# A change to a kernel

A Trainium2 kernel in Tile. Each change is traced through the code before it is run; then its result is given, and at the end why.

## The inputs

From the reference program:

~~~python
D_MODEL = 1024
BATCH = 1
SEQ = 256
DEPTH = 2
N_A_LAYERS = DEPTH // 2
N_B_LAYERS = DEPTH - N_A_LAYERS
CONV_WIDTH = 3
D_FF = 2816
N_HEADS = 8
QK_NOPE_DIM = 128
QK_ROPE_DIM = 64
V_HEAD_DIM = 128
Q_LORA_RANK = 512
KV_LORA_RANK = 256
ROPE_THETA = 10000.0
RMS_EPS = 1e-6
Q_BLOCK = 128
DEPTH_2 = 1
GRID_W = 64
CTX_LEN = 256
N_MIXERS = 3
EPS = 1e-6
D_FF_2 = 4 * D_MODEL
N_DIRS = 2
GLA_HEADS = 4
GLA_DK = D_MODEL // 2
GLA_DV = D_MODEL
GLA_HK = GLA_DK // GLA_HEADS
GLA_HV = GLA_DV // GLA_HEADS
GLA_IN = 2 * GLA_DK + 2 * GLA_DV
GLA_GATE_RANK = 16
GLA_TAU = 16.0
GLA_CHUNK = 64
MLSTM_HEADS = 4
MLSTM_INNER = 2 * D_MODEL
MLSTM_HD = MLSTM_INNER // MLSTM_HEADS
MLSTM_QKV_BLOCK = 4
MLSTM_N_BLOCKS = MLSTM_INNER // MLSTM_QKV_BLOCK
MLSTM_CONV = 4
MLSTM_CHUNK = 64
POOL_WINDOWS = (2, 4, 8, 16)
POOL_GROUP = D_MODEL // len(POOL_WINDOWS)
_drawn_inputs = setup_inputs
def setup_inputs(seed=0):
    out = dict(first_inputs(seed))
    for name, value in second_inputs(seed + 1).items():
        if name != "x":
            out[name + "_2"] = value
    return out
def setup_inputs(seed=0):
    import zlib
    import numpy as np
    out = dict(_drawn_inputs(seed))
    spreads = {}
    factors = {'b_mix_norm': 8.0,
     'b_q_norm': 8.0,
     'kv_in_norm': 8.0,
     'kv_norm': 8.0,
     'ffn_norm': 3.268,
     'final_norm': 2.715,
     'ada_b_2': 3.254,
     'norm1_g_2': 6.989,
     'norm2_g_2': 19.681,
     'gla_b_a_2': 6.241,
     'gla_g_head_2': 8.0,
     'final_g_2': 7.732}
    for name, (base, spread) in spreads.items():
        noise = np.random.default_rng([zlib.crc32(name.encode()), seed]).standard_normal(out[name].shape)
        drawn = base * np.exp(spread * noise) if base else spread * noise
        out[name] = jnp.asarray(drawn.astype(out[name].dtype))
    for name, factor in factors.items():
        out[name] = (out[name] * factor).astype(out[name].dtype)
    return out
~~~

## The kernel

This version passes the check below.

~~~python
from contextlib import ExitStack
import concourse.bass as bass
from concourse import mybir
from concourse._compat import with_exitstack
F32 = mybir.dt.float32
F32R = mybir.dt.float32r
I32 = mybir.dt.int32
AF = mybir.ActivationFunctionType
ALU = mybir.AluOpType
AX = mybir.AxisListType
P = 128
T = 256
D = 1024
KD = D // P
FF = 2816
KF = FF // P
HEADS = 8
GH = 4
GC = 64
NC_ = T // GC
EPS = 1e-6
UP_PREFIX = 1
DOWN_PARTS = ((0, 8), (8, 15), (15, 22))
SLOTS = 35
AHEAD = 8
YIELD = 300
RAW = 6
VEC = {}
_n = 0
for _name, _w in (
    ("c", 8), ("c_ctx", 8), ("a_mix_norm", 8), ("a_conv", 24), ("b_mix_norm", 8), ("b_q_norm", 4), ("kv_in_norm", 8),
    ("kv_norm", 2), ("ffn_norm", 16), ("ffn_conv", 264), ("final_norm", 8), ("norm1_g", 8),
    ("norm2_g", 8), ("ada_b", 48), ("gla_b_a", 8), ("gla_g_head", 8), ("final_g", 8),
):
    VEC[_name] = _n
    _n += _w
NVEC = _n
CON = {}
_n = 0
for _name, _w in (("ident", 128), ("zero", 128), ("causal", 128), ("fold", 128), ("cs", 256), ("m0", 128), ("m1", 128)):
    CON[_name] = _n
    _n += _w
NCON = _n
@with_exitstack
def tile_kernel(ctx: ExitStack, tc, ins, out, stop=None):
    nc = tc.nc
    PSUM = bass.MemoryType.PSUM
    cp = ctx.enter_context(tc.tile_pool(name="cp", bufs=1))
    wp = ctx.enter_context(tc.tile_pool(name="wp", bufs=1))
    sp = ctx.enter_context(tc.tile_pool(name="sp", bufs=1))
    pp = ctx.enter_context(tc.tile_pool(name="pp", bufs=1, space=PSUM))
    dve, pe = nc.vector, nc.tensor
    tables = {AF.Sqrt: "sqrt_and_others", AF.Silu: "silu_and_others",
              AF.Exp: "natural_log_exp_and_others", AF.Ln: "natural_log_exp_and_others"}
    group = {"set": None, "now": [], "before": []}
    order_only = mybir.DependencyInfo(mybir.DependencyClass.NoSync, mybir.DependencyReason.DATA)
    def act(out, in_, func, **kw):
        table = tables.get(func)
        if table and table != group["set"]:
            group.update(set=table, now=[], before=group["now"])
            load = nc.scalar.preload_act_table_set(table).ins
            for i in group["before"]:
                tc.add_manual_dep(load, i.name, order_only, reason="table sets")
            group["before"].append(load)
        ins = nc.scalar.activation(out, in_, func, **kw).ins
        if table:
            for i in group["before"]:
                tc.add_manual_dep(ins, i.name, order_only, reason="table sets")
            group["now"].append(ins)
    def slot(name, dtype=F32):
        return sp.tile([P, 4 * T], dtype, tag="s", name=name, bufs=SLOTS)
    def quarters(t):
        return t.rearrange("p (a b) -> p a b", b=T)
    def work(name, n=T):
        return sp.tile([P, n], F32, tag="w", name=name, bufs=12, padded_shape=[P, T])
    def small(name, n=2):
        return sp.tile([P, n], F32, tag="t", name=name, bufs=12, padded_shape=[P, 16])
    def mm_ps(*shape):
        return pp.tile([P] + list(shape or (T,)), F32, tag="mm", name="mm", bufs=6)
    def ax_ps(*shape):
        return pp.tile([P] + list(shape or (T,)), F32, tag="ax", name="ax", bufs=2)
    order = []
    def use(*srcs):
        order.extend(srcs)
    def use_all(name, n):
        use(*[ins[name][u] for u in range(n)])
    def use_ffn(layer):
        use(*[ins["ffn_w_up"][layer, u] for u in range(2 * KF)])
        use(*[ins["ffn_w_down"][layer, m, :, a * P:b * P] for m in range(KD) for a, b in DOWN_PARTS])
    use_all("a_w_in", 24)
    use_all("a_w_out", 8)
    use_ffn(0)
    use_all("w_dkv", 3)
    use_all("b_w_dq", 4)
    use_all("w_ukv", 4)
    use_all("b_w_uq", 8)
    use_all("b_w_o", 8)
    use_ffn(1)
    use(ins["gla_a1"])
    use_all("gla_k", 4)
    stacked = len(order)
    use(ins["gla_a2"])
    use_all("gla_q", 4)
    use_all("gla_v", 8)
    use_all("gla_r", 8)
    use_all("gla_w_o", 8)
    use_all("mlp_w1", 32)
    use(*[ins["mlp_w2"][m, :, j * D:(j + 1) * D] for m in range(KD) for j in range(4)])
    raws, halves = {}, {}
    state = {"load": 0, "split": 0, "use": 0, "ahead": AHEAD}
    def load_to(n):
        while state["load"] < min(n, len(order)):
            i = state["load"]
            raws[i] = wp.tile([P, order[i].shape[-1]], F32, tag="raw", name="raw", bufs=RAW, padded_shape=[P, D])
            nc.sync.dma_start(raws[i], order[i])
            state["load"] += 1
    def split_to(n):
        while state["split"] < min(n, len(order)):
            i = state["split"]
            load_to(i + 1)
            t = raws.pop(i)
            n_ = t.shape[-1]
            hi = slot("hi", F32R)[:, :n_]
            lo = None if i == stacked else slot("lo", F32R)[:, :n_]
            with tc.high_priority(offset=-YIELD):
                act(hi, t, AF.Copy)
                if i == stacked:
                    q = slice(64, 96)
                    dve.tensor_tensor(hi[q], t[q], hi[q].bitcast(F32), op=ALU.subtract)
                else:
                    dve.tensor_tensor(lo, t, hi.bitcast(F32), op=ALU.subtract)
            halves[i] = (hi, lo)
            state["split"] += 1
            load_to(i + 1 + RAW)
    later = []
    def tick():
        due = [e for e in later if e[0] <= 0]
        later[:] = [[n - 1, f] for n, f in later if n > 0]
        for _, f in due:
            f()
    def defer(n, f):
        later.append([n, f])
    def flush():
        while later:
            later.sort(key=lambda e: e[0])
            later.pop(0)[1]()
    def unit():
        i = state["use"]
        state["use"] += 1
        split_to(min(i + state["ahead"], state["split"] + 2) if i < state["split"] else i + 1)
        return halves.pop(i)
    def mm3(ps, w, a, first, last):
        pe.matmul(ps, lhsT=w[0], rhs=a[:, 0], start=first, stop=False)
        pe.matmul(ps, lhsT=w[0], rhs=a[:, 1], start=False, stop=False)
        pe.matmul(ps, lhsT=w[1], rhs=a[:, 0], start=False, stop=last)
    def mm3_tok(ps, w, a, i, first, last):
        ah, al = a[:, 0, i * P:(i + 1) * P], a[:, 1, i * P:(i + 1) * P]
        pe.matmul(ps, lhsT=ah, rhs=w[0], start=first, stop=False)
        pe.matmul(ps, lhsT=al, rhs=w[0], start=False, stop=False)
        pe.matmul(ps, lhsT=ah, rhs=w[1], start=False, stop=last)
    def cols(w, k, n=P):
        return w[0][:, k * n:(k + 1) * n], w[1][:, k * n:(k + 1) * n]
    def project(A, w=None):
        w = w or unit()
        ps = mm_ps()
        for k in range(KD):
            if A[k] is None:
                flush()
            mm3(ps, cols(w, k), A[k], k == 0, k == KD - 1)
        tick()
        return ps
    class Pairs(list):
        def __init__(self, n):
            super().__init__([None] * n)
            self.tiles = {}
        def new(self, k):
            if k // 2 not in self.tiles:
                self.tiles[k // 2] = slot("a", F32R).rearrange("p (k q t) -> p k q t", k=2, q=2)
            self[k] = self.tiles[k // 2][:, k % 2]
            return self[k]
        def scaled(self, k, src, g):
            a = self.new(k)
            act(a[:, 0], src, AF.Copy, scale=g)
            dve.scalar_tensor_tensor(a[:, 1], src, g, a[:, 0].bitcast(F32), op0=ALU.mult, op1=ALU.subtract)
        def split(self, k, src):
            a = self.new(k)
            act(a[:, 0], src, AF.Copy)
            dve.tensor_tensor(a[:, 1], src, a[:, 0].bitcast(F32), op=ALU.subtract)
        def normed(self, k, src, g, r):
            t = work("n")
            dve.scalar_tensor_tensor(t, src, g, r, op0=ALU.mult, op1=ALU.mult)
            self.split(k, t)
        def modulated(self, k, src, g, r, shift):
            t = work("n")
            dve.scalar_tensor_tensor(t, src, g, r, op0=ALU.mult, op1=ALU.mult)
            a = self.new(k)
            act(a[:, 0], t, AF.Identity, bias=shift)
            dve.scalar_tensor_tensor(a[:, 1], t, shift, a[:, 0].bitcast(F32), op0=ALU.add, op1=ALU.subtract)
    vec = cp.tile([P, NVEC], F32, name="vec")
    nc.sync.dma_start(vec[:, :48], ins["vec"][:, :48])
    load_to(1)
    h = []
    for j in range(KD // 2):
        t = cp.tile([P, 2, T], F32, name=f"h{j}")
        nc.sync.dma_start(t, ins["x"][:, 2 * j:2 * j + 2])
        h += [t[:, 0], t[:, 1]]
    load_to(3)
    nc.sync.dma_start(vec[:, 48:], ins["vec"][:, 48:])
    load_to(RAW)
    con = cp.tile([P, NCON], F32, name="con")
    nc.sync.dma_start(con, ins["con"])
    ones = cp.tile([P, T], F32, name="ones")
    nc.gpsimd.memset(ones, 1.0)
    eps = cp.tile([P, 1], F32, name="eps")
    nc.gpsimd.memset(eps, EPS)
    def v(name, i):
        return vec[:, VEC[name] + i:VEC[name] + i + 1]
    def c(name, n=P):
        return con[:, CON[name]:CON[name] + n]
    ident = c("ident")
    class Stats:
        def __init__(self, n):
            self.n, self.acc = n, None
        def add(self, src):
            sq = work("sq")
            act(sq, src, AF.Square)
            if self.acc is None:
                self.acc = sq
            else:
                dve.tensor_tensor(self.acc, self.acc, sq, op=ALU.add)
        def rstd(self):
            ps = ax_ps()
            pe.matmul(ps, lhsT=ones[:, :P], rhs=self.acc, start=True, stop=True)
            sd = work("sd")
            act(sd, ps, AF.Sqrt, scale=1.0 / self.n, bias=eps)
            r = cp.tile([P, T], F32, name="rstd", tag="rstd", bufs=3)
            dve.reciprocal(r, sd)
            return r
    def conv(dst, ps, w0, w1, w2):
        act(dst, ps, AF.Copy, scale=w2)
        dve.scalar_tensor_tensor(dst[:, 1:], ps[:, :T - 1], w1, dst[:, 1:], op0=ALU.mult, op1=ALU.add)
        dve.scalar_tensor_tensor(dst[:, 2:], ps[:, :T - 2], w0, dst[:, 2:], op0=ALU.mult, op1=ALU.add)
    def out_proj(Zs, done, stages=()):
        begun = []
        def advance(e, to):
            m, w, ps, k0 = e
            for k in range(k0, to):
                if Zs[k] is None:
                    flush()
                mm3(ps, cols(w, k), Zs[k], k == 0, k == KD - 1)
            e[3] = max(k0, to)
        for m, (to, fn) in enumerate(stages):
            begun.append([m, unit(), mm_ps(), 0])
            for e in begun:
                advance(e, to)
            tick()
            fn()
        for m in range(KD):
            e = begun[m] if m < len(begun) else [m, unit(), mm_ps(), 0]
            advance(e, KD)
            if m >= len(begun):
                tick()
            defer(0, lambda m=m, ps=e[2]: done(m, ps))
            if m < len(begun):
                tick()
    def close(m, ps, g, st, A):
        dve.tensor_tensor(h[m], ps, h[m], op=ALU.add)
        if g is not None:
            A.scaled(m, h[m], v(*g(m)))
        st.add(h[m])
    def finish():
        flush()
        for k in range(KD):
            nc.sync.dma_start(out[:, k], h[k])
    ada_ps, ada_w, ada_n = {}, {}, [0, 0]
    mod = cp.tile([P, 48, 2], F32, name="mod")
    cz = cp.tile([P, KD, 32], F32, name="cz")
    def ada_load(n):
        while ada_n[0] < min(n, 24):
            u = ada_n[0]
            ada_w[u] = [slot("ada") for _ in range(2)]
            for half in range(2):
                nc.sync.dma_start(ada_w[u][half], ins["ada_w"][2 * u + half])
            ada_n[0] += 1
    def ada_step(ahead=2):
        n = ada_n[1]
        if n >= 24:
            return
        ada_n[1] += 1
        ada_load(n + 1 + ahead)
        g, k = n // 8, n % 8
        if k == 0:
            ada_ps[g] = ax_ps(512)
        ps = ada_ps[g]
        w = ada_w.pop(n)
        for j in range(4):
            pe.matmul(ps[32 * j:32 * j + 32], lhsT=cz[:, k], rhs=w[j // 2][:, (j % 2) * 512:(j % 2 + 1) * 512],
                      start=(k == 0), stop=(k == 7))
        if k == 7:
            rows = slot("rows")[:, :512]
            act(rows, ps, AF.Copy)
            def turn():
                pt = ax_ps(4, P)
                for s in range(4):
                    pe.transpose(pt[:, s], rows[:, s * P:(s + 1) * P], ident)
                b = vec[:, VEC["ada_b"] + 16 * g:VEC["ada_b"] + 16 * g + 16].rearrange("p (j s) -> p j s", s=4)
                src = pt.rearrange("p s (j q) -> p j s q", q=32)
                dst = mod[:, 16 * g:16 * g + 16].rearrange("p (j s) q -> p j s q", s=4)
                for q in range(2):
                    dve.tensor_tensor(dst[:, :, :, q], src[:, :, :, q], b, op=ALU.add)
            defer(1, turn)
    nc.gpsimd.memset(cz, 0.0)
    act(cz[:, :, 0], vec[:, VEC["c"]:VEC["c"] + KD], AF.Silu)
    act(cz[:, :, 1], vec[:, VEC["c_ctx"]:VEC["c_ctx"] + KD], AF.Silu)
    A, st = Pairs(KD), Stats(D)
    split_to(1)
    for k in range(KD):
        A.scaled(k, h[k], v("a_mix_norm", k))
    split_to(2)
    for k in range(KD):
        st.add(h[k])
    Z = Pairs(KD)
    for f in range(KD):
        pc = project(A)
        if f == 0:
            r = st.rstd()
            r2 = cp.tile([P, T], F32, name="r2")
            dve.tensor_tensor(r2, r, r, op=ALU.mult)
        ct = work("ct")
        dve.tensor_tensor(ct, pc, r2, op=ALU.mult)
        ph = project(A)
        pr = work("pr")
        dve.tensor_tensor(pr, ph, ct, op=ALU.mult)
        y = work("y")
        conv(y, pr, v("a_conv", f), v("a_conv", 8 + f), v("a_conv", 16 + f))
        dve.tensor_tensor(y, y, r, op=ALU.mult)
        if f == 0:
            ada_load(2)
        pb = project(A)
        def gate(f=f, pb=pb, y=y):
            dve.tensor_tensor(y, pb, y, op=ALU.mult)
            Z.split(f, y)
        defer(0, gate)
        if f > 0:
            ada_step()
    st, A = Stats(D), Pairs(KD)
    out_proj(Z, lambda m, ps: close(m, ps, lambda m: ("ffn_norm", m), st, A))
    if stop == "mixA":
        return finish()
    def ffn(layer, A, st, done, side=lambda n: None):
        B, Y = Pairs(KD), Pairs(KF)
        r = None
        for f in range(KF):
            gu = []
            for j in range(2):
                ps = project(A if f < UP_PREFIX else B)
                if r is None:
                    r = st.rstd()
                dst = work("gu")
                fi = layer * 132 + f + j * KF
                taps = [v("ffn_conv", fi + 44 * q) for q in range(3)]
                if f < UP_PREFIX:
                    un = work("un")
                    dve.tensor_tensor(un, ps, r, op=ALU.mult)
                    ps = un
                conv(dst, ps, *taps)
                gu.append(dst)
                if f < UP_PREFIX:
                    per = KD // (2 * UP_PREFIX)
                    for k in range((2 * f + j) * per, (2 * f + j + 1) * per):
                        B.normed(k, h[k], v("ffn_norm", 8 * layer + k), r)
            def act_mul(f=f, gu=gu):
                g, u = gu
                sg = work("sg")
                act(sg, g, AF.Silu)
                dve.tensor_tensor(u, sg, u, op=ALU.mult)
                Y.split(f, u)
            defer(1, act_mul)
            side(f)
        for m in range(KD):
            ps = mm_ps()
            for a, b in DOWN_PARTS:
                w = unit()
                for k in range(a, b):
                    if Y[k] is None:
                        flush()
                    mm3(ps, cols(w, k - a), Y[k], k == 0, k == KF - 1)
                tick()
            defer(0, lambda m=m, ps=ps: done(m, ps))
            side(KF + m)
    st2, A2 = Stats(D), Pairs(KD)
    ffn(0, A, st, lambda m, ps: close(m, ps, lambda m: ("kv_in_norm", m), st2, A2), lambda n: ada_step() if n < KF else None)
    if stop == "ffn0":
        return finish()
    CK, CQ, stk, stq = Pairs(2), Pairs(4), Stats(256), Stats(512)
    def latent(ps, g, st, out, k):
        t = work("lat")
        dve.tensor_tensor(t, ps, r, op=ALU.mult)
        out.scaled(k, t, g)
        st.add(t)
    cs = c("cs", T)
    ps = project(A2)
    r = st2.rstd()
    latent(ps, v("kv_norm", 0), stk, CK, 0)
    A3 = Pairs(KD)
    for k in range(KD):
        A3.scaled(k, h[k], v("b_mix_norm", k))
    latent(project(A2), v("kv_norm", 1), stk, CK, 1)
    ps = project(A2)
    tk = work("tk")
    dve.tensor_tensor(tk, cs, r, op=ALU.mult)
    dve.tensor_tensor(tk, ps, tk, op=ALU.mult)
    kr = cp.tile([P, T], F32, name="kr")
    latent(project(A3), v("b_q_norm", 0), stq, CQ, 0)
    ps = ax_ps()
    pe.matmul(ps, lhsT=c("fold"), rhs=tk, start=True, stop=True)
    act(kr, ps, AF.Copy)
    rk = stk.rstd()
    latent(project(A3), v("b_q_norm", 1), stq, CQ, 1)
    latent(project(A3), v("b_q_norm", 2), stq, CQ, 2)
    pcol = ax_ps(4)
    for i in range(2):
        pe.matmul(pcol[:, 2 * i:2 * i + 2], lhsT=rk[:, i * P:(i + 1) * P], rhs=ident[:, :2], start=True, stop=True)
    rcol = small("rcol", 4)
    act(rcol, pcol, AF.Copy)
    latent(project(A3), v("b_q_norm", 3), stq, CQ, 3)
    KN = [quarters(slot("kn")) for _ in range(2)]
    for n in range(2):
        w = unit()
        for j in range(4):
            ps = mm_ps()
            for k in range(2):
                mm3(ps, cols(w, 2 * j + k), CK[k], k == 0, k == 1)
            dve.tensor_tensor(KN[n][:, j], ps, rk, op=ALU.mult)
        if n == 0:
            rq = stq.rstd()
            csq = cp.tile([P, T], F32, name="csq")
            dve.tensor_tensor(csq, cs, rq, op=ALU.mult)
        tick()
    VV = [slot("vv") for _ in range(2)]
    for n in range(2):
        w = unit()
        for i in range(2):
            ps = mm_ps(512)
            for k in range(2):
                mm3_tok(ps, cols(w, k, 512), CK[k], i, k == 0, k == 1)
            act(VV[i][:, n * 512:(n + 1) * 512], ps, AF.Copy, scale=rcol[:, 2 * i:2 * i + 1])
        tick()
    SC = float((128 + 64) ** -0.5)
    ZO = Pairs(HEADS)
    QH, SM, PT = {}, {}, {}
    qpair = {}
    def queries(n):
        w = unit()
        pn, pr = mm_ps(), mm_ps()
        for k in range(4):
            mm3(pn, cols(w, k), CQ[k], k == 0, k == 3)
        for k in range(4):
            mm3(pr, cols(w, 4 + k), CQ[k], k == 0, k == 3)
        tick()
        if n % 2 == 0:
            qpair[n // 2] = quarters(slot("q"))
        q = qpair[n // 2][:, 2 * (n % 2):2 * (n % 2) + 2]
        dve.tensor_tensor(q[:, 0], pn, rq, op=ALU.mult)
        dve.tensor_tensor(q[:, 1], pr, csq, op=ALU.mult)
        QH[n] = q
    def scores(n):
        q = QH.pop(n)
        kn = KN[n // 4][:, n % 4]
        ps = ax_ps(2, T)
        if n % 2 == 0:
            SM[n] = quarters(slot("sm"))
            SM[n + 1] = SM[n]
        sm = SM[n][:, 2 * (n % 2):2 * (n % 2) + 2]
        SM[n] = sm
        for b in range(2):
            e = (b + 1) * P
            pe.matmul(ps[:, b, :e], lhsT=q[:, 0, b * P:e], rhs=kn[:, :e], start=True, stop=False)
            pe.matmul(ps[:, b, :e], lhsT=q[:, 1, b * P:e], rhs=kr[:, :e], start=False, stop=True)
        mx, tot = small("mx"), small("tot")
        mask = con[:, CON["zero"]:CON["zero"] + 2 * P]
        for b in range(2):
            e = (b + 1) * P
            dve.tensor_tensor_reduce(sm[:, b, :e], ps[:, b, :e], mask[:, 2 * P - e:], scale=1.0, scalar=-3e38,
                                     op0=ALU.add, op1=ALU.max, accum_out=mx[:, b:b + 1])
        dve.tensor_scalar(mx, mx, -SC, None, op0=ALU.mult)
        for b in range(2):
            e = (b + 1) * P
            act(sm[:, b, :e], sm[:, b, :e], AF.Exp, scale=SC, bias=mx[:, b:b + 1], accum_out=tot[:, b:b + 1])
        dve.reciprocal(tot, tot)
        for b in range(2):
            e = (b + 1) * P
            dve.tensor_scalar(sm[:, b, :e], sm[:, b, :e], tot[:, b:b + 1], None, op0=ALU.mult)
    def turned(n):
        sm = SM.pop(n)
        pt = ax_ps(3 * P)
        pe.transpose(pt[:, :P], sm[:, 0, :P], ident)
        pe.transpose(pt[:, P:2 * P], sm[:, 1, :P], ident)
        pe.transpose(pt[:, 2 * P:], sm[:, 1, P:], ident)
        PT[n] = slot("pt")[:, :3 * P]
        act(PT[n], pt, AF.Copy)
    def values(n):
        pt = PT.pop(n)
        po = ax_ps()
        o = n * P
        pe.matmul(po, lhsT=VV[0][:, o:o + P], rhs=pt[:, :T], start=True, stop=False)
        pe.matmul(po[:, P:], lhsT=VV[1][:, o:o + P], rhs=pt[:, T:], start=False, stop=True)
        ZO.split(n, po)
    for n in range(HEADS):
        queries(n)
        if n >= 3:
            values(n - 3)
        if n >= 2:
            turned(n - 2)
        if n >= 1:
            scores(n - 1)
    values(HEADS - 3)
    turned(HEADS - 2)
    scores(HEADS - 1)
    def late(n):
        values(HEADS - 2 + n)
        if n == 0:
            turned(HEADS - 1)
    st, A = Stats(D), Pairs(KD)
    out_proj(ZO, lambda m, ps: close(m, ps, lambda m: ("ffn_norm", 8 + m), st, A),
             ((5, lambda: late(0)), (6, lambda: late(1)), (7, lambda: None)))
    if stop == "mla":
        return finish()
    def md(i, m, which=0):
        return mod[:, 8 * i + m, which:which + 1]
    CX = []
    G1 = cp.tile([P, KD, 2], F32, name="g1")
    G2 = cp.tile([P, KD], F32, name="g2")
    for q in range(2):
        dve.scalar_tensor_tensor(G1[:, :, q], mod[:, 8:16, q], 1.0, vec[:, VEC["norm1_g"]:VEC["norm1_g"] + KD], op0=ALU.add, op1=ALU.mult)
    dve.scalar_tensor_tensor(G2, mod[:, 32:40, 0], 1.0, vec[:, VEC["norm2_g"]:VEC["norm2_g"] + KD], op0=ALU.add, op1=ALU.mult)
    stc, AC = Stats(D), Pairs(KD)
    rc = []
    def side(n):
        if n == KF - 1:
            for j in range(2):
                t = slot("cx")
                nc.sync.dma_start(quarters(t), ins["ctx"][:, 4 * j:4 * j + 4])
                CX.extend(quarters(t)[:, q] for q in range(4))
        if KF <= n < KF + 4:
            stc.add(CX[2 * (n - KF)])
            stc.add(CX[2 * (n - KF) + 1])
        if n == KF + 4:
            rc.append(stc.rstd())
        if n >= KF + 4:
            for k in range(2 * (n - KF - 4), 2 * (n - KF - 4) + 2):
                AC.modulated(k, CX[k], G1[:, k, 1:2], rc[0], md(0, k, 1))
    stf = Stats(D)
    ffn(1, A, st, lambda m, ps: close(m, ps, None, stf, None), side)
    if stop == "ffn1":
        return finish()
    TAU = 1.0 / 16.0
    st1, AL = Stats(D), Pairs(KD)
    reset = cp.tile([P, 4 * T], F32, name="reset")
    nc.gpsimd.memset(reset, 1.0)
    nc.gpsimd.memset(reset[:, ::GC], 0.0)
    def gates_in(A, w):
        pz = project(A, w)
        zz = slot("zz", F32R)[:, :T]
        act(zz, pz, AF.Copy)
        dve.tensor_tensor(zz[32:64], pz[32:64], zz[32:64].bitcast(F32), op=ALU.subtract)
        return zz
    def gates_out(zz, w):
        la = []
        for d in range(2):
            az, mz = quarters(slot("az")), quarters(slot("la"))
            for hp in range(2):
                ps = mm_ps(2, T)
                for j in range(2):
                    n = 4 * d + 2 * hp + j
                    pe.matmul(ps[:, j], lhsT=w[0][:, n * P:(n + 1) * P], rhs=zz, start=True, stop=True)
                    act(az[:, 2 * hp + j], ps[:, j], AF.Abs, bias=v("gla_b_a", n))
                    dve.tensor_scalar(mz[:, 2 * hp + j], ps[:, j], v("gla_b_a", n), 0.0, op0=ALU.add, op1=ALU.min)
            la.append((az, mz))
        return la
    def log_gates(la):
        for az, mz in la:
            act(az, az, AF.Exp, scale=-1.0)
            act(az, az, AF.Ln, bias=1.0)
            dve.tensor_tensor(mz, mz, az, op=ALU.subtract)
        return [mz for _, mz in la]
    def back(t, d):
        return t[:, ::-1] if d else t
    def second_norm():
        r = st1.rstd()
        for m in range(KD):
            AL.modulated(m, h[m], G1[:, m, 0:1], r, md(0, m))
    KC, KL, QL = (quarters(slot(n)) for n in ("kc", "kl", "ql"))
    wa = unit()
    zc = gates_in(AC, wa)
    r = stf.rstd()
    for m in range(KD):
        dve.scalar_tensor_tensor(h[m], h[m], v("final_norm", m), r, op0=ALU.mult, op1=ALU.mult)
        st1.add(h[m])
    wk = []
    for n in range(GH):
        wk.append(unit())
        act(KC[:, n], project(AC, wk[n]), AF.Copy)
        if n == 1:
            second_norm()
    wa2 = unit()
    lc = gates_out(zc, wa2)
    zl = gates_in(AL, wa)
    lc = log_gates(lc)
    for n in range(GH):
        act(KL[:, n], project(AL, wk[n]), AF.Copy)
    ll = log_gates(gates_out(zl, wa2))
    for n in range(GH):
        act(QL[:, n], project(AL), AF.Copy, scale=float(P ** -0.5))
    KX = []
    def context_decays():
        for d, la in enumerate(lc):
            e, g = quarters(slot("ec")), quarters(slot("eg"))
            for n in range(GH):
                dve.tensor_tensor_scan(back(e[:, n], 1 - d), ones, back(la[:, n], 1 - d), 0.0, op0=ALU.mult, op1=ALU.add)
            if d == 0:
                act(g[:, :, :T - 1], e[:, :, 1:], AF.Exp, scale=TAU)
                nc.gpsimd.memset(g[:, :, T - 1:], 1.0)
            else:
                act(g[:, :, 1:], e[:, :, :T - 1], AF.Exp, scale=TAU)
                nc.gpsimd.memset(g[:, :, :1], 1.0)
            dve.tensor_tensor(g, KC, g, op=ALU.mult)
            KX.append(g)
    VC, VL = ([slot(n) for _ in range(2)] for n in ("vc", "vl"))
    def value_half(n, between={}):
        ps = [mm_ps(512) for _ in range(4)]
        for kk in range(4):
            w = unit()
            for q, A in ((0, AC), (2, AL)):
                for i in range(2):
                    for k2 in range(2):
                        mm3_tok(ps[q + i], cols(w, k2, 512), A[2 * kk + k2], i, kk + k2 == 0, kk == 3 and k2 == 1)
            tick()
            if kk in between:
                between[kk]()
        for i in range(2):
            act(VC[i][:, n * 512:(n + 1) * 512], ps[i], AF.Copy)
            act(VL[i][:, n * 512:(n + 1) * 512], ps[2 + i], AF.Copy)
    KT, SX = [None] * GH, [quarters(slot("sx")) for _ in range(2)]
    def states(n):
        ps = ax_ps(2, T)
        for d in range(2):
            for i in range(2):
                pe.matmul(ps[:, d], lhsT=KT[n][:, d, i], rhs=VC[i][:, n * T:(n + 1) * T], start=(i == 0), stop=(i == 1))
        act(SX[n // 2][:, 2 * (n % 2):2 * (n % 2) + 2], ps, AF.Copy)
    def turn_keys(n):
        pt = ax_ps(4, P)
        for q in range(4):
            pe.transpose(pt[:, q], KX[q // 2][:, n, (q % 2) * P:(q % 2 + 1) * P], ident)
        if n % 2 == 0:
            KT[n] = slot("kt").rearrange("p (n d i s) -> p n d i s", n=2, d=2, i=2)
            KT[n + 1] = KT[n][:, 1]
            KT[n] = KT[n][:, 0]
        act(KT[n].rearrange("p d i s -> p (d i) s"), pt, AF.Copy)
    QD, KG, KE, Q2, Q1, K1 = ([None] * 2 for _ in range(6))
    def by_chunk(t):
        return t.rearrange("p (c u) -> p c u", u=GC)
    def decays(d):
        fl = "p a b -> p (a b)"
        b, x, qd, kg, ke, q2, cross = (slot(nm) for nm in ("b", "x", "qd", "kg", "ke", "q2", "cross"))
        dve.tensor_tensor_scan(back(b, d), reset, back(ll[d].rearrange(fl), d), 0.0, op0=ALU.mult, op1=ALU.add)
        last = by_chunk(b)[:, :, 0:1] if d else by_chunk(b)[:, :, GC - 1:]
        dve.tensor_tensor(by_chunk(x), last.to_broadcast([P, 16, GC]), by_chunk(b), op=ALU.subtract)
        el, cum = small("el", 16), small("cum", 16)
        act(el.unsqueeze(2), last, AF.Exp, scale=TAU)
        act(qd, b, AF.Exp, scale=TAU)
        act(kg, b, AF.Exp, scale=-TAU)
        act(ke, x, AF.Exp, scale=TAU)
        dve.tensor_tensor(qd, QL.rearrange(fl), qd, op=ALU.mult)
        dve.tensor_tensor(kg, KL.rearrange(fl), kg, op=ALU.mult)
        dve.tensor_tensor(ke, KL.rearrange(fl), ke, op=ALU.mult)
        C, E = cum.rearrange("p (n c) -> p n c", c=4), el.rearrange("p (n c) -> p n c", c=4)
        s = (3, 2, 1, 0) if d else (0, 1, 2, 3)
        nc.gpsimd.memset(C[:, :, s[0]], 1.0)
        dve.tensor_copy(C[:, :, s[1]], E[:, :, s[0]])
        dve.tensor_tensor(C[:, :, s[2]], C[:, :, s[1]], E[:, :, s[1]], op=ALU.mult)
        dve.tensor_tensor(C[:, :, s[3]], C[:, :, s[2]], E[:, :, s[2]], op=ALU.mult)
        dve.tensor_tensor(by_chunk(q2), by_chunk(qd), cum.unsqueeze(2).to_broadcast([P, 16, GC]), op=ALU.mult)
        q1, k1 = (cross[:, o:o + 512].rearrange("p (n t) -> p n t", n=GH) for o in (0, 512))
        near, far = (1, 0) if d else (0, 1)
        Qc, Kc = (t.rearrange("p (n c u) -> p n c u", n=GH, u=GC) for t in (qd, ke))
        def put(dst, at, src, scale):
            o = dst[:, :, at * GC:(at + 1) * GC]
            if scale is None:
                act(o, src, AF.Copy)
            else:
                dve.tensor_tensor(o, src, scale.unsqueeze(2).to_broadcast([P, GH, GC]), op=ALU.mult)
        put(q1, near, Qc[:, :, s[2]], None)
        put(q1, far, Qc[:, :, s[3]], E[:, :, s[2]])
        put(k1, near, Kc[:, :, s[0]], E[:, :, s[1]])
        put(k1, far, Kc[:, :, s[1]], None)
        QD[d], KG[d], KE[d], Q2[d] = (quarters(t) for t in (qd, kg, ke, q2))
        Q1[d], K1[d] = q1, k1
    def heads(t):
        return t.rearrange("p (n t) -> p n t", n=GH)
    AT = [None] * 2
    XT = slot("xt")
    def within(d, i):
        ps, pc = ax_ps(GH, P), ax_ps(GH, GC)
        at = heads(slot("at")[:, :512])
        nc.gpsimd.memset(at, 0.0)
        s0, t0 = (1, 0) if d else (0, 1)
        tt = slice(i * P, (i + 1) * P)
        for n in range(GH):
            pe.matmul(ps[:, n], lhsT=KG[d][:, n, tt], rhs=QD[d][:, n, tt], start=True, stop=True)
        ks, qs = (2 * i + s0) * GC, (2 * i + t0) * GC
        rows = slice(s0 * GC, (s0 + 1) * GC)
        for n in range(GH):
            pe.matmul(pc[rows, n], lhsT=KE[d][:, n, ks:ks + GC], rhs=QD[d][:, n, qs:qs + GC], start=True, stop=True)
        dve.copy_predicated(at, c("m1" if d else "m0").bitcast(I32).unsqueeze(1).to_broadcast([P, GH, P]), ps)
        dve.tensor_copy(at[rows, :, t0 * GC:(t0 + 1) * GC], pc[rows])
        if d:
            dve.tensor_tensor(AT[i], AT[i], at, op=ALU.add)
        else:
            AT[i] = at
    def across(d):
        ps = ax_ps(GH, P)
        for n in range(GH):
            pe.matmul(ps[:, n], lhsT=K1[d][:, n], rhs=Q1[d][:, n], start=True, stop=True)
        act(heads(XT[:, 512 * d:512 * d + 512]), ps, AF.Copy)
    value_half(0, {0: lambda: decays(0), 1: lambda: decays(1), 2: context_decays})
    value_half(1, {q: lambda q=q: turn_keys(q) for q in range(4)})
    ON = [quarters(slot("on")) for _ in range(2)]
    SS = {}
    def outputs(n, i):
        ps = ax_ps()
        tt = slice(i * P, (i + 1) * P)
        vv = slice(n * T, (n + 1) * T)
        sx = SX[n // 2][:, 2 * (n % 2):2 * (n % 2) + 2]
        pe.matmul(ps, lhsT=Q2[0][:, n, tt], rhs=sx[:, 0], start=True, stop=False)
        pe.matmul(ps, lhsT=Q2[1][:, n, tt], rhs=sx[:, 1], start=False, stop=False)
        pe.matmul(ps, lhsT=heads(XT[:, 512 * (1 - i):512 * (2 - i)])[:, n], rhs=VL[1 - i][:, vv], start=False, stop=False)
        pe.matmul(ps, lhsT=AT[i][:, n], rhs=VL[i][:, vv], start=False, stop=True)
        on = ON[n // 2][:, 2 * (n % 2) + i]
        j = 2 * (n % 2) + i
        if j == 0:
            SS[n // 2] = small("ss", 4)
        ss = SS[n // 2]
        act(on, ps, AF.Square, accum_out=ss[:, j:j + 1])
        act(on, ps, AF.Copy)
        if j == 3:
            act(ss, ss, AF.Sqrt, scale=1.0 / T, bias=eps)
            dve.reciprocal(ss, ss)
            for q in range(4):
                act(ON[n // 2][:, q], ON[n // 2][:, q], AF.Copy, scale=ss[:, q:q + 1])
    ZG = Pairs(KD)
    SG = [quarters(slot("sg")) for _ in range(2)]
    def gated(n):
        pt = ax_ps(2, T)
        for half in range(2):
            for i in range(2):
                pe.transpose(pt[:, half, i * P:(i + 1) * P], ON[n // 2][:, 2 * (n % 2) + i, half * P:(half + 1) * P], ident)
        for half in range(2):
            f = 2 * n + half
            y = work("zg")
            dve.scalar_tensor_tensor(y, pt[:, half], v("gla_g_head", f), SG[f // 4][:, f % 4], op0=ALU.mult, op1=ALU.mult)
            ZG.split(f, y)
    def silu_r(f):
        act(SG[f // 4][:, f % 4], project(AL), AF.Silu)
    silu_r(0)
    within(0, 0)
    states(0)
    silu_r(1)
    within(0, 1)
    across(0)
    states(1)
    silu_r(2)
    within(1, 0)
    states(2)
    silu_r(3)
    within(1, 1)
    across(1)
    states(3)
    for n in range(GH):
        outputs(n, 0)
        outputs(n, 1)
    silu_r(4)
    gated(0)
    silu_r(5)
    gated(1)
    silu_r(6)
    silu_r(7)
    st2, A = Stats(D), Pairs(KD)
    def mixed(m, ps):
        dve.scalar_tensor_tensor(h[m], ps, md(2, m), h[m], op0=ALU.mult, op1=ALU.add)
        A.scaled(m, h[m], G2[:, m:m + 1])
        st2.add(h[m])
    out_proj(ZG, mixed, ((4, lambda: gated(2)), (4, lambda: gated(3)), (6, lambda: None)))
    if stop == "gla":
        return finish()
    M3 = cp.tile([P, KD, 2, 2], F32R, name="m3")
    for q in range(2):
        act(M3[:, :, 0, q], mod[:, 24:32, 0], AF.Copy)
        dve.tensor_tensor(M3[:, :, 1, q], mod[:, 24:32, 0], M3[:, :, 0, q].bitcast(F32), op=ALU.subtract)
    B, Y = Pairs(KD), Pairs(32)
    r = None
    for f in range(32):
        rl = work("rl")
        if f < 2 * UP_PREFIX:
            w = unit()
            ps = mm_ps(T + 2)
            for k in range(KD):
                mm3(ps[:, T:], cols(w, k), M3[:, k], k == 0, k == KD - 1)
            for k in range(KD):
                if A[k] is None:
                    flush()
                mm3(ps[:, :T], cols(w, k), A[k], k == 0, k == KD - 1)
            tick()
            if r is None:
                r = st2.rstd()
            shift = small("shift", 1)
            act(shift, ps[:, T:T + 1], AF.Copy)
            un = work("un")
            dve.tensor_tensor(un, ps[:, :T], r, op=ALU.mult)
            act(rl, un, AF.Relu, bias=shift)
            per = KD // (2 * UP_PREFIX)
            for k in range(f * per, (f + 1) * per):
                B.modulated(k, h[k], G2[:, k:k + 1], r, md(3, k))
        else:
            act(rl, project(B), AF.Relu)
        a = Y.new(f)
        y = work("y")
        act(a[:, 0], rl, AF.Square)
        dve.tensor_tensor(y, rl, rl, op=ALU.mult)
        dve.tensor_tensor(a[:, 1], y, a[:, 0].bitcast(F32), op=ALU.subtract)
    stl = Stats(D)
    for m in range(KD):
        ps = mm_ps()
        for j in range(4):
            w = unit()
            for k in range(8):
                mm3(ps, cols(w, k), Y[8 * j + k], j + k == 0, j == 3 and k == 7)
            tick()
        def last(m=m, ps=ps):
            dve.scalar_tensor_tensor(h[m], ps, md(5, m), h[m], op0=ALU.mult, op1=ALU.add)
            stl.add(h[m])
        defer(0, last)
    if stop == "mlp":
        return finish()
    flush()
    r = stl.rstd()
    for m in range(KD):
        dve.scalar_tensor_tensor(h[m], h[m], v("final_g", m), r, op0=ALU.mult, op1=ALU.mult)
        (nc.sync if m % 2 else nc.scalar).dma_start(out[:, m], h[m])
def _layout(i):
    import numpy as np
    f = np.float32
    g = {k: np.asarray(v) for k, v in i.items()}
    def tiles(w):
        k, m = w.shape
        return w.reshape(k // P, P, m // P, P).transpose(2, 1, 0, 3).reshape(m // P, P, k)
    def feat(v):
        v = v.reshape(-1, v.shape[-1])
        return v.reshape(v.shape[0], -1, P).transpose(2, 0, 1).reshape(P, -1)
    def tok(x):
        return x.T.reshape(KD, P, T).transpose(1, 0, 2)
    o = {}
    o["x"] = tok(g["x"][0])
    o["ctx"] = tok(g["ctx_2"][0])
    o["vec"] = np.concatenate([feat(g[n]) for n in (
        "c_2", "c_ctx_2", "a_mix_norm", "a_conv", "b_mix_norm", "b_q_norm", "kv_in_norm", "kv_norm", "ffn_norm", "ffn_conv",
        "final_norm", "norm1_g_2", "norm2_g_2", "ada_b_2", "gla_b_a_2", "gla_g_head_2", "final_g_2")], axis=1)
    con = np.zeros((P, NCON), f)
    eye = np.eye(P, dtype=f)
    p, q = np.arange(P)[:, None], np.arange(P)[None, :]
    con[:, CON["ident"]:][:, :P] = eye
    con[:, CON["causal"]:][:, :P] = np.where(q <= p, f(0), f(-1e30))
    con[:, CON["fold"]:][:, :P] = (p % 64 == q % 64)
    inv = (f(1.0) / (f(10000.0) ** (np.arange(0, 64, 2, dtype=f) / f(64)))).astype(f)
    ang = (np.arange(T, dtype=f)[:, None] * inv[None, :]).astype(f)
    cos, sin = np.cos(ang).astype(f).T, np.sin(ang).astype(f).T
    con[:, CON["cs"]:][:, :T] = np.concatenate([cos, cos, -sin, sin])
    same = (p // GC) == (q // GC)
    con[:, CON["m0"]:][:, :P] = same & (p <= q)
    con[:, CON["m1"]:][:, :P] = same & (p >= q)
    o["con"] = con
    w = g["a_w_in"][0]
    b, c, hh = tiles(w[:, :D]), tiles(w[:, D:2 * D]), tiles(w[:, 2 * D:])
    o["a_w_in"] = np.stack([c, hh, b], axis=1).reshape(24, P, D)
    o["a_w_out"] = tiles(g["a_w_out"][0])
    o["ffn_w_up"] = np.stack([
        np.stack([tiles(w[:, :FF]), tiles(w[:, FF:])], axis=1).reshape(2 * KF, P, D) for w in g["ffn_w_up"]])
    o["ffn_w_down"] = np.stack([tiles(w) for w in g["ffn_w_down"]])
    def twice(w):
        a, b = w[..., :32], w[..., 32:]
        return np.concatenate([a, b, b, a], axis=-1)
    w = g["w_dkv"]
    o["w_dkv"] = tiles(np.concatenate([w[:, :256], twice(w[:, 256:])], axis=1))
    o["b_w_dq"] = tiles(g["b_w_dq"][0])
    w = g["b_w_uq"][0].reshape(512, HEADS, 192)
    o["b_w_uq"] = np.stack([
        np.concatenate([tiles(w[:, n, :P])[0], tiles(twice(w[:, n, P:]))[0]], axis=1) for n in range(HEADS)])
    w = g["w_ukv"].reshape(256, HEADS, 256)
    kn = tiles(np.ascontiguousarray(w[:, :, :P]).reshape(256, D))
    kn = kn.reshape(2, 4, P, 256).transpose(0, 2, 1, 3).reshape(2, P, D)
    vv = np.ascontiguousarray(w[:, :, P:]).reshape(2, P, 2, 512).transpose(2, 1, 0, 3).reshape(2, P, D)
    o["w_ukv"] = np.concatenate([kn, vv])
    o["b_w_o"] = tiles(g["b_w_o"][0])
    w = g["ada_w_2"][0]
    o["ada_w"] = w.reshape(8, P, 3, 2, 1024).transpose(2, 0, 3, 1, 4).reshape(48, P, D)
    w = g["gla_w_in_2"][0]
    o["gla_q"], o["gla_k"], o["gla_r"] = tiles(w[:, :512]), tiles(w[:, 512:1024]), tiles(w[:, 2048:])
    o["gla_v"] = w[:, 1024:2048].reshape(4, 2, P, 2, 512).transpose(3, 0, 2, 1, 4).reshape(8, P, D)
    a1 = np.zeros((D, P), f)
    a2 = np.zeros((P, 2, 512), f)
    for q in range(3):
        for d in range(2):
            at = slice(32 * q + 16 * d, 32 * q + 16 * d + 16)
            a1[:, at] = g["gla_w_a1_2"][0, d]
            a2[at, d] = g["gla_w_a2_2"][0, d]
    o["gla_a1"] = tiles(a1)[0]
    o["gla_a2"] = a2.reshape(P, D)
    o["gla_w_o"] = tiles(g["gla_w_o_2"][0])
    o["mlp_w1"] = tiles(g["mlp_w1_2"][0])
    o["mlp_w2"] = tiles(g["mlp_w2_2"][0])
    return {k: np.ascontiguousarray(a) for k, a in o.items()}
def _build(shapes, stop=None):
    import concourse.bacc as _bacc
    import concourse.tile as _tile
    nc = _bacc.Bacc("TRN2", target_bir_lowering=False, num_devices=1)
    ins = {n: nc.dram_tensor(f"in_{n}", s, F32, kind="ExternalInput").ap() for n, s in shapes.items()}
    out = nc.dram_tensor("out_0", (P, KD, T), F32, kind="ExternalOutput").ap()
    with _tile.TileContext(nc) as tc:
        tile_kernel(tc, ins, out, stop)
    return nc
def kernel(**inputs):
    import numpy as np
    from concourse.bass_utils import run_bass_kernel_spmd as _run
    arrays = _layout(inputs)
    nc = _build({n: a.shape for n, a in arrays.items()})
    r = _run(nc, [{f"in_{n}": a for n, a in arrays.items()}], core_ids=[0])
    got = r.results[0]["out_0"]
    return np.ascontiguousarray(got.transpose(2, 1, 0)).reshape(1, T, D)
~~~

## The check

Each version is built for the chip and then run in the instruction-level simulator with its race detector on. The run must end, and the outputs must be finite and agree with the reference within bounds. A version can fail by a data race, a semaphore race, a deadlock, NaN or inf, wrong values, a read of memory that it has not written, or a refusal by the build. The simulator fills memory that was never written with NaN and refuses most reads of bytes that still belong to an earlier tile. Tile gives a tile its slot at its first write; tiles of one tag take their slots in the order in which the code first writes them, while other ready work may be reordered; a deadlock over slots is found when the kernel is built. The race detector takes semaphore waits and drains, with what follows from them, as order. Queue order serves between TensorE's matmuls and transposes, except in the row-tile case below; on another engine it does not order a compute instruction's write after an earlier compute instruction's read, whatever the distance. It also counts as data races, when nothing orders them, two engines on one PSUM bank and 32-partition quadrant, reads included; two matmuls from different row tiles of one tiling mode into one bank and quadrant; and two Pool instructions in which different Q7 cores both read or both write the same 16 partitions, the cores being counted from each operand's start partition. A wait on an engine's compute instruction covers its earlier compute instructions. Most reads of SBUF or PSUM bytes last written under another tensor's name are refused, padding included.

## Change 1, to the kernel above

~~~diff
--- before.py
+++ after.py
@@ -98,10 +98,11 @@
     use_ffn(1)
     use(ins["gla_a1"])
     use_all("gla_k", 4)
+    use_all("gla_v", 4)
     stacked = len(order)
     use(ins["gla_a2"])
     use_all("gla_q", 4)
-    use_all("gla_v", 8)
+    use(*[ins["gla_v"][u] for u in range(4, 8)])
     use_all("gla_r", 8)
     use_all("gla_w_o", 8)
     use_all("mlp_w1", 32)
@@ -591,18 +592,31 @@
         for m in range(KD):
             AL.modulated(m, h[m], G1[:, m, 0:1], r, md(0, m))
     KC, KL, QL = (quarters(slot(n)) for n in ("kc", "kl", "ql"))
+    VC, VL = ([slot(n) for _ in range(2)] for n in ("vc", "vl"))
+    def values_part(A, w, ps, kk):
+        for i in range(2):
+            for k2 in range(2):
+                mm3_tok(ps[i], cols(w, k2, 512), A[2 * kk + k2], i, kk + k2 == 0, kk == 3 and k2 == 1)
+    def values_out(dst, ps, n):
+        for i in range(2):
+            act(dst[i][:, n * 512:(n + 1) * 512], ps[i], AF.Copy)
     wa = unit()
     zc = gates_in(AC, wa)
     r = stf.rstd()
     for m in range(KD):
         dve.scalar_tensor_tensor(h[m], h[m], v("final_norm", m), r, op0=ALU.mult, op1=ALU.mult)
         st1.add(h[m])
-    wk = []
+    wk, wv = [], []
     for n in range(GH):
         wk.append(unit())
         act(KC[:, n], project(AC, wk[n]), AF.Copy)
         if n == 1:
             second_norm()
+    ps = [mm_ps(512) for _ in range(2)]
+    for kk in range(4):
+        wv.append(unit())
+        values_part(AC, wv[kk], ps, kk)
+    values_out(VC, ps, 0)
     wa2 = unit()
     lc = gates_out(zc, wa2)
     zl = gates_in(AL, wa)
@@ -626,21 +640,6 @@
                 nc.gpsimd.memset(g[:, :, :1], 1.0)
             dve.tensor_tensor(g, KC, g, op=ALU.mult)
             KX.append(g)
-    VC, VL = ([slot(n) for _ in range(2)] for n in ("vc", "vl"))
-    def value_half(n, between={}):
-        ps = [mm_ps(512) for _ in range(4)]
-        for kk in range(4):
-            w = unit()
-            for q, A in ((0, AC), (2, AL)):
-                for i in range(2):
-                    for k2 in range(2):
-                        mm3_tok(ps[q + i], cols(w, k2, 512), A[2 * kk + k2], i, kk + k2 == 0, kk == 3 and k2 == 1)
-            tick()
-            if kk in between:
-                between[kk]()
-        for i in range(2):
-            act(VC[i][:, n * 512:(n + 1) * 512], ps[i], AF.Copy)
-            act(VL[i][:, n * 512:(n + 1) * 512], ps[2 + i], AF.Copy)
     KT, SX = [None] * GH, [quarters(slot("sx")) for _ in range(2)]
     def states(n):
         ps = ax_ps(2, T)
@@ -723,8 +722,21 @@
         for n in range(GH):
             pe.matmul(ps[:, n], lhsT=K1[d][:, n], rhs=Q1[d][:, n], start=True, stop=True)
         act(heads(XT[:, 512 * d:512 * d + 512]), ps, AF.Copy)
-    value_half(0, {0: lambda: decays(0), 1: lambda: decays(1), 2: context_decays})
-    value_half(1, {q: lambda q=q: turn_keys(q) for q in range(4)})
+    ps = [mm_ps(512) for _ in range(2)]
+    for kk in range(4):
+        values_part(AL, wv[kk], ps, kk)
+        if kk < 2:
+            decays(kk)
+    values_out(VL, ps, 0)
+    pc, pl = ([mm_ps(512) for _ in range(2)] for _ in range(2))
+    for kk in range(4):
+        w = unit()
+        values_part(AC, w, pc, kk)
+        values_part(AL, w, pl, kk)
+        if kk == 0:
+            context_decays()
+    values_out(VC, pc, 1)
+    values_out(VL, pl, 1)
     ON = [quarters(slot("on")) for _ in range(2)]
     SS = {}
     def outputs(n, i):
@@ -764,17 +776,21 @@
         act(SG[f // 4][:, f % 4], project(AL), AF.Silu)
     silu_r(0)
     within(0, 0)
-    states(0)
+    turn_keys(0)
     silu_r(1)
     within(0, 1)
     across(0)
-    states(1)
+    turn_keys(1)
+    states(0)
     silu_r(2)
     within(1, 0)
-    states(2)
+    turn_keys(2)
+    states(1)
     silu_r(3)
     within(1, 1)
     across(1)
+    turn_keys(3)
+    states(2)
     states(3)
     for n in range(GH):
         outputs(n, 0)
@@ -785,18 +801,19 @@
     gated(1)
     silu_r(6)
     silu_r(7)
-    st2, A = Stats(D), Pairs(KD)
+    st2, A = Stats(D), [None] * KD
     def mixed(m, ps):
         dve.scalar_tensor_tensor(h[m], ps, md(2, m), h[m], op0=ALU.mult, op1=ALU.add)
-        A.scaled(m, h[m], G2[:, m:m + 1])
+        a = slot("a3", F32R)[:, :2 * T + 4].rearrange("p (q t) -> p q t", q=2)
+        act(a[:, 0, T:], mod[:, 24 + m, 0:1].to_broadcast([P, 2]), AF.Copy)
+        dve.tensor_tensor(a[:, 1, T:], mod[:, 24 + m, 0:1].to_broadcast([P, 2]), a[:, 0, T:].bitcast(F32), op=ALU.subtract)
+        act(a[:, 0, :T], h[m], AF.Copy, scale=G2[:, m:m + 1])
+        dve.scalar_tensor_tensor(a[:, 1, :T], h[m], G2[:, m:m + 1], a[:, 0, :T].bitcast(F32), op0=ALU.mult, op1=ALU.subtract)
+        A[m] = a
         st2.add(h[m])
     out_proj(ZG, mixed, ((4, lambda: gated(2)), (4, lambda: gated(3)), (6, lambda: None)))
     if stop == "gla":
         return finish()
-    M3 = cp.tile([P, KD, 2, 2], F32R, name="m3")
-    for q in range(2):
-        act(M3[:, :, 0, q], mod[:, 24:32, 0], AF.Copy)
-        dve.tensor_tensor(M3[:, :, 1, q], mod[:, 24:32, 0], M3[:, :, 0, q].bitcast(F32), op=ALU.subtract)
     B, Y = Pairs(KD), Pairs(32)
     r = None
     for f in range(32):
@@ -805,11 +822,9 @@
             w = unit()
             ps = mm_ps(T + 2)
             for k in range(KD):
-                mm3(ps[:, T:], cols(w, k), M3[:, k], k == 0, k == KD - 1)
-            for k in range(KD):
                 if A[k] is None:
                     flush()
-                mm3(ps[:, :T], cols(w, k), A[k], k == 0, k == KD - 1)
+                mm3(ps, cols(w, k), A[k], k == 0, k == KD - 1)
             tick()
             if r is None:
                 r = st2.rstd()
~~~

### Trace

1. The diff, in order.
- `order`: four `gla_v` units now sit between `gla_k` and `gla_a2`, the rest after `gla_q`.
- `VC`, `VL` (tag "s") are named earlier; `values_part` and `values_out` replace `value_half`.
- `wv` keeps four units; the first half of `VC` is computed before `wa2 = unit()`, in two `mm` tiles.
- The first half of `VL` reuses `wv` later; the second half uses `pc`, `pl` (four `mm` tiles).
- `turn_keys` moves among the `silu_r` calls.
- `mixed` writes eight "a3" slots of 516 columns; `M3` goes; the MLP prefix runs one group 258 wide.

2. Does the unit order match the uses? The uses are `wa`, k0–k3, v0–v3, `wa2`, four `project(AL)` for `QL`, v4–v7, then r. The list reads a1, k0–k3, v0–v3, a2, q0–q3, v4–v7, r. `stacked` is taken just before `gla_a2`, so its one-tile form falls on the right index. This closes.

3. The new accumulation groups: `values_part` starts at `kk + k2 == 0` and stops at kk=3, k2=1, per i. Each `mm_ps(512)` is 2048 bytes, one bank, so i=0 and i=1 do not share `has_written` bits; the Trainium skill's PSUM page says a start clears only its own bank and quadrants. Closed.

4. Is the 258-wide group sound? `a[:, 0]` covers 256 scaled columns and two `mod` columns, and both parts of each half are written in `mixed` before `A[m] = a`. The output is 1032 bytes in one bank, and `ps[:, T:T + 1]` still holds the shift. The broadcast source has step 0, is read only, and sits in SBUF. Closed.

5. Key order: `turn_keys(0)` creates `KT[0]` and `KT[1]`; each `states(n)` comes after `turn_keys(n)`, and `KX` is filled by `context_decays` at kk=0 of the second half. `VC` is complete by then. Closed.

6. Now the 35 slots of tag "s". A normal unit holds two slots (hi, lo), a2 one, `AC` and `AL` four each (eight halves, two per slot), `KC` one, `zc` one. `unit()` splits up to index i+7. Longer lives are the new thing here: `wv` holds four units until the late `AL` pass.
- `wa`: units wa, k0–k3, v0–v2.
- k0 adds v3; k1 adds a2; k2 adds q0; k3 adds q1. `second_norm()` at n=1 writes `AL`.
- After k3: wa 2, k 8, v 8, a2 1, q0–q1 4 = 23; with AC 4, AL 4, zc 1, KC 1 the sum is 33.
- Unit v0 adds q2: 35, full.
- Unit v1 adds q3: 37 wanted.

7. Being above 35 is not by itself fatal: q3 may wait if something frees without needing q3 or a later "s" tile. The old code shows the same excess: at its `wa2` the sum is wa 2, k 8, a2 1, q 8, v0–v2 6, plus 10, again 35, and then `gates_out` needs four more for `az`, `mz`. There the gate matmuls fill four `mm` tiles out of six. Two `mm` tiles remain, enough for `project(AL, wa)` and `project(AL, wk[0])`. These read only `AL` and finished weights, so wa and k0 release four slots, and zc one more. The four gate tiles are served, and the passing count agrees with the rule.

8. Can the new code do likewise for q3? Everything after the request, in the order of the `mm` tag:
- `ps = [mm_ps(512) for _ in range(2)]` takes two `mm` slots, first written at kk=0. They are drained by `act(dst[i][...], ps[i], AF.Copy)` into `VC`. `VC` is a new "s" tile, first written after the q3 split, and after the splits of v4 and v5 made by units v2 and v3.
- `gates_out` then takes four `mm` slots, drained by `act(az...)` and `dve.tensor_scalar(mz...)`, again later "s" tiles.
- That makes six `mm` tiles in use. `project(AL, wa)` needs a seventh, so wa cannot be released, nor k0 after it.

9. What does free, then? v0–v3 finish their `AC` pass, but `values_part(AL, wv[kk], ps, kk)` still needs them much later. `AC` is needed with v4–v7. a2 is needed for the second `gates_out`. `KC` waits for `context_decays`. q0–q2 wait for their `QL` projects, which stand later in the `mm` order. `AL` waits for all of these. `zc` alone ends, once the eight gate matmuls have run: its slot goes to q3's `hi`.

10. So q3's `lo` has no slot. It needs wa or k0 gone; those need a seventh `mm` tile; that needs `VC` or `az` written; both stand behind `lo` in the first-write order of tag "s". Does `tc.high_priority(offset=-YIELD)` open it? It changes when the split is issued among ready work, while tiles of one tag still take slots in code order. Even were the splits to yield, the tiles strictly required at the end of the first `gates_out` are wa 2, k 8, v 8, a2 1, AC 4, AL 4, zc 1, KC 1, VC 2, gates 4 = 35, with no room for one prefetched q unit.

11. Remaining places, briefly: the eight a3 slots replace four and come after the GLA tiles die; `M3` frees space in `cp`. Neither adds an earlier fault.

12. Forecast: the arithmetic, order and operands close. The cycle between the "s" slots and the six `mm` slots follows from code order alone, and it is met when the kernel is built, before any value exists. A deadlock is expected; the remaining doubt is how far the lowered priority of the splits may change their slot order.

Verdict before the run: it deadlocks (chance of passing: 12 in 100).

### Result

The version deadlocked.

~~~text
DeadlockException: Deadlock detected!
Tile hi_7994 (needed by I-7996, InstActivation from kernel.py::65) is waiting for a slot of tag 's' of pool 'sp' (bufs=35); all of that tag's slots are held by a_7419, a_7517, a_7615, a_7713, a_7876, a_7885, a_7894, a_7903, hi_7488, hi_7525, hi_7559, hi_7586, hi_7623, hi_7657, hi_7684, hi_7730, hi_7805, hi_7837, hi_7910, hi_7942, hi_7976, kc_7723, lo_7489, lo_7526, lo_7560, lo_7587, lo_7624, lo_7658, lo_7685, lo_7731, lo_7806, lo_7911, lo_7943, lo_7977, zz_7765.
Tile mm_8088 (needed by I-8089, InstMatmult from kernel.py::154) is waiting for a slot of tag 'mm' (without tag= or offset=, a tile's tag is its name) of pool 'pp' (bufs=6); all of that tag's slots are held by mm_7974, mm_7975, mm_8058, mm_8065, mm_8074, mm_8081.
Tile raw_7998 (needed by I-7999, InstDMACopy from kernel.py::116) is waiting for a slot of tag 'raw' (without tag= or offset=, a tile's tag is its name) of pool 'wp' (bufs=6); all of that tag's slots are held by raw_7734, raw_7809, raw_7840, raw_7914, raw_7946, raw_7980.
If the tiles on a line above must be live at the same time, raise bufs= for their tag or give some of them another tag.
  line 950, in kernel: nc = _build({n: a.shape for n, a in arrays.items()})
  line 943, in _build: with _tile.TileContext(nc) as tc:
~~~

## Trying a fix

Steps 8 to 10 found this cycle. The message shows 35 held, 13 `hi` and 12 `lo` through q2; `hi_7994` is q3's. `mm_8088` is the seventh tile of step 8. Unlike step 9, `zz_7765` stays: same-bank order puts j=1 gate matmuls behind waiting `az` drains. A repair must postpone q splits.

~~~diff
--- before.py
+++ after.py
@@ -613,4 +613,5 @@
         if n == 1:
             second_norm()
+            state["ahead"] = 1
     ps = [mm_ps(512) for _ in range(2)]
     for kk in range(4):
@@ -625,4 +626,6 @@
         act(KL[:, n], project(AL, wk[n]), AF.Copy)
     ll = log_gates(gates_out(zl, wa2))
+    state["ahead"] = 4
+    split_to(state["use"] + 2)
     for n in range(GH):
         act(QL[:, n], project(AL), AF.Copy, scale=float(P ** -0.5))
@@ -802,4 +805,5 @@
     silu_r(6)
     silu_r(7)
+    state["ahead"] = AHEAD
     st2, A = Stats(D), [None] * KD
     def mixed(m, ps):
~~~

Splits stop at a2, so `VC` 2 and gates 4 replace the three q units: exactly 35, after which `zc`, wa and k0 to k3 free eleven. At the `QL` loop 24 remain; four units bring 32, `QL` 33. Four ahead gives 34 in `decays(1)` and 35 in `context_decays`. The risks are the zero margin at two places and a fault hidden in the 258-wide group. Chance of passing: 83 in 100.

The patched version passed the check.

The pass confirms that capping the prefetch cures the fault for the check; the patched version was not run on a chip. It gives up splitting q units before the first gates and keeps a shorter prefetch until `st2, A`. No run tested the later two hunks alone. "must postpone q splits" is too strong if it means all four: by count, q0 and q1 could stay. "35 in `context_decays`" is 33 once the first direction's releases are counted.

## Why change 1 failed

The deciding rule comes from the check's text: tiles of one tag are first written in code order, so a prefetched split goes ahead of every later "s" tile, even one whose write would free a slot. Before the change the four gate tiles left two of the six "mm" tiles free. The `AL` projects of wa and k0 could run in those and give back four "s" slots.

On a chip. The build stops while the instructions are being ordered, so no program exists and nothing reaches a chip.

The trace in hindsight. The forecast was right; steps 6 and 8 decided it, and the sums of steps 6 to 8 recount.

Step 9 is false where it says "`zc` alone ends" and "its slot goes to q3's `hi`". Step 10 therefore puts the wait one tile late with "q3's `lo` has no slot": already `hi` has none. Step 7 counts the same early release in "and zc one more"; the four slots of wa and k0 are enough there.

Step 10's sum of 35 is right, but "with no room for one prefetched q unit" does not follow. It counts wa and k0 as required. With only q0 and q1 split, `VC` still fits and frees two "mm" tiles, so wa and k0 can go before `az` and `mz` take their slots. The patched version splits no q unit there and meets the sum exactly.

The first result settles step 12's doubt: the lowered priority of the splits did not open the cycle. Step 11's "come after the GLA tiles die" rested on no count, and `ZG` is still live when the a3 slots are written. Step 5's "`VC` is complete by then" holds for the `states` calls, not for kk=0 of the second half, since `values_out(VC, pc, 1)` comes after that loop.

To carry over. When a change lengthens the life of tiles of an SBUF tag, or adds PSUM tiles drained into that tag, count both tags in first-write order, prefetched tiles included. Wherever a tag is full, check that some release can be reached with the slots that are still free.
